# A change to a kernel

A Trainium2 kernel in raw Bass. Each change is traced through the code before it is run; then its result is given, and at the end why.

## The inputs

From the reference program:

~~~python
D_MODEL = 1024
BATCH = 1
SEQ = 1024
DEPTH = 2
GRID_W = 64
CTX_LEN = 256
MIX_WIDTH = D_MODEL
F_GROUPS = 4
F_CH = MIX_WIDTH // 2 // F_GROUPS
F_WIDTH = F_GROUPS * F_CH
H_DIFF = 4
DH = MIX_WIDTH // 2 // H_DIFF // 2
DV = 2 * DH
QK_WIDTH = H_DIFF * 2 * DH
ATT_WIDTH = H_DIFF * DV
F0 = 0
Q0 = F0 + F_WIDTH
K0 = Q0 + QK_WIDTH
V0 = K0 + QK_WIDTH
G0 = V0 + ATT_WIDTH
EVEN_IN = G0 + MIX_WIDTH
CONV_WIDTH = MIX_WIDTH
CONV_K = 3
ODD_IN = 4 * CONV_WIDTH
N_EVEN = (DEPTH + 1) // 2
N_ODD = DEPTH // 2
ROPE_BASE = 10000.0
Q_BLOCK = 128
EPS = 1e-6
ATTN_SCALE = DH ** -0.5
DEPTH_2 = 1
D_RG = D_MODEL
RG_BLOCK_W = 256
RG_BLOCKS = D_RG // RG_BLOCK_W
CONV_W = 4
RG_C = 8.0
HG_EXPAND = 128
HG_HEADS = D_MODEL // HG_EXPAND
HG_DK = HG_EXPAND
HG_DV = D_MODEL // HG_HEADS
HG_CHUNK = 32
F_MIN = 1e-30
D_FF = 4 * D_MODEL
NORM_EPS = 1e-6
SPLIT_SIZES = (D_RG, D_RG, HG_HEADS * HG_DK, HG_HEADS * HG_DK, HG_HEADS * HG_DV, HG_HEADS * HG_DV, D_MODEL, D_MODEL)
def setup_inputs(seed=0):
    out = dict(first_inputs(seed))
    for name, value in second_inputs(seed + 1).items():
        if name != "x":
            out[name + "_2"] = value
    return out
def setup_inputs(seed=0):
    import zlib
    import numpy as np
    out = dict(_drawn_inputs(seed))
    spreads = {}
    factors = {'even_q_norm': 8.0,
     'even_k_norm': 8.0,
     'even_lambda_q1': 8.0,
     'even_lambda_q2': 3.228,
     'even_subln': 6.681,
     'norm_mix_2': 7.257,
     'b_r_2': 45.131,
     'b_i_2': 35.306,
     'hg_norm_2': 24.88,
     'norm_mlp_2': 18.59,
     'norm_final_2': 7.419,
     'conv_b_2': 6.322}
    for name, (base, spread) in spreads.items():
        noise = np.random.default_rng([zlib.crc32(name.encode()), seed]).standard_normal(out[name].shape)
        drawn = base * np.exp(spread * noise) if base else spread * noise
        out[name] = __import__('jax').numpy.asarray(drawn.astype(out[name].dtype))
    for name, factor in factors.items():
        out[name] = (out[name] * factor).astype(out[name].dtype)
    return out
~~~

## The kernel

This version passes the check below. Parts that the changes do not touch are left out, as marked.

~~~python
import concourse.bass as bass
from concourse import mybir
import numpy as np
F32 = mybir.dt.float32
F32R = mybir.dt.float32r
I32 = mybir.dt.int32
ALU = mybir.AluOpType
ACT = mybir.ActivationFunctionType
AX = mybir.AxisListType
P = 128
D = 1024
N = 1024
NC = 256
NK = NC + N
KT = D // P
NT = N // P
GRID_W = 64
GROUPS = 4
HEADS = 4
DH = 64
HG_HEADS = 8
LEVELS = 7
EPS = 1e-6
LAM_INIT = 0.8 - 0.6 * float(np.exp(-0.3 * 0))
SCALE = DH ** -0.5
F_MIN = 1e-30
RG_C = 8.0
# ... lines 28 to 33 left out
HALF_ROWS = ("even_q_norm", "even_k_norm")
LAMBDAS = ("even_lambda_q1", "even_lambda_k1", "even_lambda_q2", "even_lambda_k2")
def columns_of(params):
    at, out = 0, {}
    for name, rows in params:
        out[name] = at
        at += rows
    return out, at
COL1, N1 = columns_of(PARAMS1)
COL2, N2 = columns_of(PARAMS2)
PHASES = [("four", 4), ("q", 4), ("k", 4), ("v", 4), ("g", 8), ("eo", 8), ("oi", 32), ("oo", 8),
          ("rg", 32), ("hg", 40), ("ho", 8), ("mlp", 64)]
BASE = {}
_at = 0
for _n, _c in PHASES:
    BASE[_n] = _at
    _at += _c
UNITS = _at
def shape_tables():
    ident = np.eye(P, dtype=np.float32)
    ones = np.ones((P, P), np.float32)
# ... lines 55 to 71 left out
    for lev in range(LEVELS):
        L = 1 << lev
# ... lines 74 to 80 left out
def build(nc, I, out_dram, x_scratch):
    names = {}
    def sem(name):
        if name not in names:
            names[name] = nc.alloc_semaphore(name)
        return names[name]
    base = 16512
    def at(name, offset, shape, dt=F32):
        return nc.alloc_sbuf_tensor_at(name, [P] + list(shape), dt, offset=base + offset)
    KB = 1024
    Hh = at("Hh", 0, [KT, N], F32R)
    Hl = at("Hl", 32 * KB, [KT, N], F32R)
# ... lines 93 to 97 left out
    ident, ones, blocks = basic[:, 0:P], basic[:, P:2 * P], basic[:, 2 * P:3 * P]
# ... lines 99 to 101 left out
    M = at("M", c0 + 2560, [48, 2])
# ... lines 103 to 108 left out
    ZERO = Dv[:, 24:32]
    LB = Dv[:, 32:40]
    OMLB = Dv[:, 40:48]
    SPL = Dv[:, 48:56]
    EPSC = Dv[:, 56:57]
    NLAM = Dv[:, 57:58]
    SUBG = Dv[:, 58:59]
    NSPL = Dv[:, 64:72]
# ... lines 117 to 119 left out
    Y = at("Y", y0, [KT, N])
    X = at("X", x0, [KT, N])
# ... lines 122 to 125 left out
    sq = at("sq", t0 + 17 * KB, [2, N])
# ... lines 127 to 131 left out
    AB = at("AB", x0, [NT, GROUPS, 2, P])
# ... lines 133 to 136 left out
    kT = at("kT", x0 + 16 * KB, [HEADS, NK])
# ... lines 138 to 144 left out
    prob = at("prob", 0, [2, 2, NK])
    probT = at("probT", 20 * KB, [2, 10, P])
    qs = at("qs", 30 * KB, [2, 2, P])
    acol = at("acol", 32 * KB, [2, 16])
    ocol = at("ocol", 33 * KB, [96])
    obig = at("obig", 34 * KB, [32, 2 * DH])
# ... lines 151 to 174 left out
    ho = at("ho", t0 + 44 * KB, [N])
# ... lines 176 to 180 left out
    sq2 = at("sq2", t0 + 40 * KB, [2, N])
    os_ = at("os_", t0 + 9 * KB, [2, D])
    PS = nc.alloc_psum_tensor("PS", [P, 4096], F32)
    def acc(s):
        return PS[:, s * 1024:(s + 1) * 1024]
    def bank(b, n=512, off=0):
        return PS[:, b * 512 + off:b * 512 + off + n]
    w_loaded = [sem("w_loaded0"), sem("w_loaded1")]
    raw_free = sem("raw_free")
    hi_ready, lo_ready = sem("hi_ready"), sem("lo_ready")
    w_free = sem("w_free")
    acc_ready = sem("acc_ready")
    acc_free = [sem("acc_free0"), sem("acc_free1")]
    def got(eng, i, n, b):
        eng.wait_ge(acc_ready, i * n + (b + 1))
    NORM = {"nx": 0, "nc": 1, "n1": 2, "n2": 3, "n3": 4, "n4": 5}
    SPLIT = {"eo": 0, "oo": 1, "ho": 2, "mlp": 3}
    def evacuated(eng, i, n, b):
        eng.wait_ge(acc_free[b % 2], i * (n // 2) + (b // 2 + 2))
    phase_end = sem("phase_end")
    met = {"pe": 0, "act": 0, "dve": 0}
    def rendezvous(name, eng):
        met[name] += 1
        eng.drain().then_inc(phase_end, 1)
        eng.wait_ge(phase_end, 3 * met[name])
    nW = I
    def mat(ap):
        return ap.rearrange("(k p) m -> p k m", p=P)
# ... lines 209 to 211 left out
    squares = {"eo": mat(nW["even_w_out"][0]), "oo": mat(nW["odd_w_out"][0]), "ho": mat(nW["w_out_2"][0])}
# ... lines 213 to 218 left out
        def unit_from(u, slot, dst, src):
            need = sp.snap(u + 1)
            sp.wait_ge(sem("rows_cleared"), 1)
            sp.wait_ge(lo_ready, need)
            sp.dma_start(dst, src).then_inc(w_loaded[slot], 16)
        def units(phase, n_iter, cols, m):
            n = len(cols)
            with sp.Fori(1, n_iter + 1) as i:
                for j, (off, step) in enumerate(cols):
                    col = sp.snap(i * step + (off - step))
                    unit_from(i * n + (BASE[phase] + j - n), j % 2, Wraw[:, j % 2, :, :], m[:, :, bass.ds(col, P)])
# ... lines 230 to 296 left out
    def pool_program(pool):
        def split(u, slot, tiles=KT):
            pool.wait_ge(hi_ready, u + 1)
            pool.tensor_tensor(Wlo[:, slot, 0:tiles, :], Wraw[:, slot, 0:tiles, :],
                               Whi[:, slot, 0:tiles, :].bitcast(F32), ALU.subtract).then_inc(lo_ready, 1)
        def splits(a, b):
            with pool.Fori(0, (b - a) // 2) as i:
                for s in range(2):
                    split(i * 2 + (a + s), (a + s) % 2)
# ... lines 306 to 310 left out
        with pool.Fori(0, 16) as j:
            for s in range(2):
                h, c = pool.snap(j // 4), pool.snap((j % 4) * 256 + s * 128)
                pool.wait_ge(sem("qs_free"), j * 2 + (s + 1))
                for m in range(2):
                    r = slice(64 * m, 64 * m + 64)
                    pool.tensor_copy(qs[r, s, m, :].rearrange("p (a n) -> p a n", a=1), qT[r, bass.ds(h, 1), bass.ds(c, P)]).then_inc(sem("qs_ready"), 1)
                    pool.drain()
        splits(BASE["eo"], BASE["rg"])
# ... lines 320 to 324 left out
    COPY, IDN, SQRT, SQUARE = ACT.Copy, ACT.Identity, ACT.Sqrt, ACT.Square
    def act_program(act):
        def split(u, slot, load, tiles=KT):
            act.wait_ge(w_loaded[slot], load)
            act.wait_ge(w_free, u + 1)
            act.activation(Whi[:, slot, 0:tiles, :], Wraw[:, slot, 0:tiles, :], COPY).then_inc(hi_ready, 1)
        def split_next(i, n, b, tiles=KT):
            b += 1
            if b < UNITS:
                split(i * n + b, b % 2, i * (8 * n) + 16 * (b // 2 + 1), tiles)
        def norm(tag, src, n, tiles_hi, shift, b0, after=None):
            if after:
                act.wait_ge(sem("x_final"), SPLIT[after] + 1)
            for k in range(KT):
                act.wait_ge(sem("sq_free"), KT * NORM[tag] + k + 1)
                act.activation(sq2[:, k % 2, 0:n] if tag == "n4" else sq[:, k % 2, 0:n], src[:, k, 0:n], SQUARE).then_inc(sem("sq_ready"), 1)
            act.wait_ge(sem("ssq_ready"), NORM[tag] + 1)
            act.activation(Rn[:, 0:n], bank(b0, n), SQRT, bias=EPSC, scale=1.0 / D).then_inc(sem("rms_root"), 1)
            if tiles_hi is None:
                return
            for k in range(KT):
                act.wait_ge(sem("scaled"), KT * NORM[tag] + k + 1)
                act.activation(tiles_hi[:, k, 0:n], tn[:, k % 2, 0:n], IDN, bias=shift(k)).then_inc(sem("norm_hi"), 1)
        def split_y(tag):
            for k in range(KT):
                act.activation(Hh[:, k, :], Y[:, k, :], COPY).then_inc(sem("y_hi"), 1)
        act.wait_ge(sem("p1_ready"), 1)
        act.activation(cs[:, :, 0], P1[:, COL1["c"]:COL1["c"] + 8], ACT.Silu).then_inc(sem("cs_ready"), 1)
# ... lines 353 to 370 left out
        with act.Fori(0, 2) as i:
            for s in range(2):
                split_next(i, 2, BASE["four"] + s)
                act.wait_ge(acc_ready, i * 2 + (s + 1))
                act.wait_ge(sem("uf_free"), i * 2 + (s + 1))
                act.activation(uf[:, s, :], acc(s), COPY).then_inc(acc_free[s], 1)
        tok = nW["token_dft"].rearrange("c (k p) n -> p c k n", p=P)
        with act.Fori(0, 2) as j:
# ... lines 379 to 384 left out
        for ph, n in (("q", N), ("k", NK)):
            with act.Fori(0, 2) as i:
                for s in range(2):
                    split_next(i, 2, BASE[ph] + s)
                    act.wait_ge(acc_ready, i * 2 + (BASE[ph] + s + 1))
# ... lines 390 to 400 left out
        with act.Fori(0, 2) as i:
            for s in range(2):
                split_next(i, 2, BASE["v"] + s)
                act.wait_ge(acc_ready, i * 2 + (BASE["v"] + s + 1))
                act.wait_ge(sem("vfm_free"), i * 2 + (s + 1))
                act.activation(qsq[:, 0:N], acc(s), COPY)
                act.wait_ge(sem("ctx_ready"), i * 2 + (4 + s + 1))
                act.activation(qsq[:, N:NK], bank(6, NC), COPY)
                act.drain().then_inc(acc_free[s], 1)
        act.wait_ge(sem("vfm_free"), 5)
        act.wait_ge(sem("qR_free"), 9)
        with act.Fori(0, 2) as i:
            for s in range(2):
                split_next(i, 2, BASE["g"] + s)
                act.wait_ge(acc_ready, i * 2 + (BASE["g"] + s + 1))
                act.wait_ge(sem("sg_free"), i * 2 + (s + 1))
                act.activation((qsq, qR)[s][:, 0:N], acc(s), ACT.Silu).then_inc(acc_free[s], 1)
        with act.Fori(0, 2) as i:
            for s in range(2):
                split_next(i, 2, BASE["g"] + 4 + s)
                act.wait_ge(acc_ready, i * 2 + (BASE["g"] + 4 + s + 1))
                act.activation(Y[:, i * 2 + (4 + s), :], acc(s), ACT.Silu).then_inc(acc_free[s], 1)
        rendezvous("act", act)
        def exps(i, s):
            act.wait_ge(sem("prob_free"), i + (s + 1))
            for m in range(2):
                act.wait_ge(sem("negmax"), i * 2 + (2 * s + m + 1))
                act.activation(prob[:, s, m, :], PS[:, 1536 * m:1536 * m + NK], ACT.Exp, bias=acol[:, s, 2 + m:3 + m],
                               scale=SCALE, accum_out=acol[:, s, 4 + m:5 + m]).then_inc(sem("exp_ready"), 1)
        def back(i, s):
            for g in range(3):
                n = 4 if g < 2 else 2
                act.wait_ge(sem("pt_psum"), i * 3 + (3 * s + g + 1))
                if g == 0:
                    act.wait_ge(sem("probT_free"), i + (s + 1))
                act.activation(probT[:, s, 4 * g:4 * g + n, :], bank(6 + g % 2, n * P).rearrange("p (t n) -> p t n", n=P),
                               COPY).then_inc(sem("pt_ready"), 1)
            act.wait_ge(sem("o_psum"), i + (s + 1))
            act.activation(obig[:, i + s, :], bank(7, P), IDN,
                           scale=acol[:, s, 6:7]).then_inc(sem("o_ready"), 1)
        exps(0, 0)
        with act.Fori(0, 15) as j:
            for s in (1, 0):
                exps(j * 2 + (0 if s else 2), s)
                back(j * 2, 1 - s)
        exps(30, 1)
        back(30, 0)
        back(30, 1)
        act.wait_ge(sem("ossq"), 1)
        act.activation(ocol[:, 32:64], ocol[:, 0:32], SQRT, bias=EPSC, scale=1.0 / (2 * DH)).then_inc(sem("oroot"), 1)
        rendezvous("act", act)
        act.dma_start(X[:, :, :].rearrange("p k n -> p (k n)"), x_scratch).then_inc(sem("x_back"), 16)
# ... lines 453 to 456 left out
        norm("n1", X, N, Hh, lambda k: M[:, 24 + k, 0:1], 4, "eo")
        rendezvous("act", act)
        with act.Fori(0, 8) as i:
            b = BASE["oi"]
            split_next(i, 4, b)
            act.wait_ge(acc_ready, i * 4 + (b + 1))
            act.wait_ge(sem("cgs_free"), i + 1)
            act.activation(cgs[:, :], acc(0), COPY).then_inc(acc_free[0], 1)
            split_next(i, 4, b + 1)
            split_next(i, 4, b + 2)
            act.wait_ge(acc_ready, i * 4 + (b + 3))
# ... lines 468 to 475 left out
        norm("n2", X, N, Hh, lambda k: ZERO[:, 0:1], 4, "oo")
        rendezvous("act", act)
# ... lines 478 to 547 left out
        norm("n3", X, N, Hh, lambda k: ZERO[:, 0:1], 4, "ho")
        rendezvous("act", act)
        def mlp_chunk(c, last):
            for k in range(8):
                split_next(c, 16, BASE["mlp"] + k)
                got(act, c, 16, BASE["mlp"] + k)
                act.wait_ge(sem("ut_free"), c * 8 + (k + 1))
                act.activation(ut[:, k % 2, :], acc(k % 2), ACT.Relu).then_inc(acc_free[k % 2], 1)
                act.wait_ge(sem("usq_ready"), c * 8 + (k + 1))
                act.activation(Uh[:, k, :], sq2[:, k % 2, :], COPY).then_inc(sem("uh_ready"), 1)
            for k in range(8):
                if not (last and k == 7):
                    split_next(c, 16, BASE["mlp"] + 8 + k)
        with act.Fori(0, 3) as c:
            mlp_chunk(c, False)
        mlp_chunk(3, True)
        norm("n4", X, N, None, None, 4, "mlp")
# ... lines 565 to 569 left out
    def dve_program(dve):
        stt, tt, ts = dve.scalar_tensor_tensor, dve.tensor_tensor, dve.tensor_scalar
        def norm(tag, src, n, hi, lo, gain, shift):
            dve.wait_ge(sem("rms_root"), NORM[tag] + 1)
            dve.reciprocal(Rn[:, 0:n], Rn[:, 0:n])
            dve.drain()
            for k in range(KT + 1):
                if k < KT:
                    dst = tn[:, k % 2, 0:n] if hi is not None else src[:, k, 0:n]
                    dve.drain()
                    stt(dst, src[:, k, 0:n], gain(k), Rn[:, 0:n], ALU.mult, ALU.mult).then_inc(sem("scaled"), 1)
                if k > 0 and hi is not None:
                    j = k - 1
                    dve.drain()
                    dve.wait_ge(sem("norm_hi"), KT * NORM[tag] + j + 1)
                    stt(lo[:, j, 0:n], tn[:, j % 2, 0:n], shift(j), hi[:, j, 0:n].bitcast(F32), ALU.add,
                        ALU.subtract).then_inc(sem("norm_lo"), 1)
        def split_y(tag):
            for k in range(KT):
                dve.wait_ge(sem("y_hi"), KT * SPLIT[tag] + k + 1)
                tt(Hl[:, k, :], Y[:, k, :], Hh[:, k, :].bitcast(F32), ALU.subtract).then_inc(sem("y_lo"), 1)
        def residual(tag, layer):
            with dve.Fori(0, 4) as i:
                for s in range(2):
                    got(dve, i, 2, BASE[tag] + s)
                    k = i * 2 + s
                    if layer is None:
                        tt(X[:, k, :], X[:, k, :], acc(s), ALU.add).then_inc(acc_free[s], 1)
                    else:
                        stt(X[:, k, :], acc(s), M[:, i * 2 + (gate(layer) + s), 0:1], X[:, k, :], ALU.mult,
                            ALU.add).then_inc(acc_free[s], 1)
            dve.drain().then_inc(sem("x_final"), 1)
# ... lines 602 to 684 left out
        for ph, n, dst, off in (("q", N, qT, 0), ("k", NK, kT, NC)):
# ... lines 686 to 714 left out
        def front(i, s):
            for m in range(2):
                dve.wait_ge(sem("s_psum"), i * 2 + (2 * s + m + 1))
                dve.reduce_max(acol[:, s, m:m + 1], PS[:, 1536 * m:1536 * m + NK], AX.X)
                dve.drain()
                ts(acol[:, s, 2 + m:3 + m], acol[:, s, m:m + 1], -SCALE, None, ALU.mult).then_inc(sem("negmax"), 1)
        def combine(i, s):
            dve.wait_ge(sem("exp_ready"), i * 2 + (2 * s + 2))
            dve.reciprocal(acol[:, s, 6:8], acol[:, s, 4:6])
            dve.drain()
            stt(acol[:, s, 8:9], acol[:, s, 4:5], acol[:, s, 7:8], NLAM, ALU.mult, ALU.mult)
            dve.drain()
            stt(prob[:, s, 0, :], prob[:, s, 1, :], acol[:, s, 8:9], prob[:, s, 0, :], ALU.mult, ALU.add).then_inc(sem("weights_ready"), 1)
# ... lines 728 to 735 left out
        dve.wait_ge(sem("o_ready"), 32)
# ... lines 737 to 747 left out
            dve.wait_ge(sem("osc_free"), b + 1)
# ... lines 749 to 758 left out
        rendezvous("dve", dve)
# ... lines 760 to 784 left out
        rendezvous("dve", dve)
# ... lines 786 to 825 left out
        with dve.Fori(0, 4) as i:
            for s in range(2):
# ... lines 828 to 839 left out
                for lev in range(LEVELS):
                    L = 1 << lev
# ... lines 842 to 885 left out
        rendezvous("dve", dve)
# ... lines 887 to 899 left out
        dve.drain().then_inc(sem("x_final"), 1)
        norm("n4", X, N, None, None, lambda k: P2[:, COL2["norm_final_2"] + k:COL2["norm_final_2"] + k + 1], None)
    def pe_program(pe):
        mm = pe.matmul
        def products(i, n, b, rhs, start=0, kt=KT, first=False):
            hi, lo = rhs
            slot = b % 2
            pe.wait_ge(lo_ready, i * n + (b + 3))
            pe.wait_ge(acc_free[slot], i * (n // 2) + (b // 2 + 1))
            for h in range(2):
                c = slice(h * 512, h * 512 + 512)
                out = acc(slot)[:, c]
                for k in range(kt):
                    if first and h == 0:
                        first(k)
                    mm(out, Whi[:, slot, k, :], hi[:, k, c], start=(k == 0), stop=False)
                    mm(out, Whi[:, slot, k, :], lo[:, k, c], start=False, stop=False)
                    last = mm(out, Wlo[:, slot, k, :], hi[:, k, c], start=False, stop=(k == kt - 1))
            last.then_inc(acc_ready, 1)
        def released(ins=None):
            pe.drain().then_inc(w_free, 1)
        def unit(i, n, b, rhs=(Hh, Hl), first=False):
            products(i, n, b, rhs, first=first)
            released()
        def norm_sum(tag, n, b0, ring=None):
            ring = sq if ring is None else ring
            for k in range(KT):
                pe.wait_ge(sem("sq_ready"), KT * NORM[tag] + k + 1)
                for c in range(0, n, 512):
                    w = min(512, n - c)
                    mm(PS[:, b0 * 512 + c:b0 * 512 + c + w], ones, ring[:, k % 2, c:c + w], start=(k == 0), stop=(k == KT - 1))
                pe.drain().then_inc(sem("sq_free"), 1)
            pe.drain().then_inc(sem("ssq_ready"), 1)
        for name, n in (("xs_free", 2), ("ada_free", 4), ("xt_free", 2), ("uf_free", 2), ("piece_free", 8),
                        ("vfm_free", 1), ("qs_free", 2), ("prob_free", 2), ("probT_free", 2), ("osc_free", 2),
                        ("z_free", 2), ("sq_free", 2)):
            pe.sem_inc(sem(name), n)
        pe.sem_inc(w_free, 2)
# ... lines 938 to 961 left out
        pe.wait_ge(sem("lamprod"), 1)
        mm(bank(7, 2), ones[0:64, :], small[0:64, 16:18], start=True, stop=True).then_inc(sem("lamsum"), 1)
        norm_sum("nx", N, 4)
        norm_sum("nc", NC, 6)
        rendezvous("pe", pe)
        pe.wait_ge(sem("chan_loaded"), 16)
        def chan_dft(i, s):
            pe.wait_ge(acc_free[s], i * 1 + 2)
            pe.wait_ge(sem("ab_ready"), i * 2 + (s + 1))
            for t in range(NT):
                ins = mm(bank(4 + t // 2, 256, (t % 2) * 256), uf[:, s, t * P:(t + 1) * P], chan[:, :], start=True, stop=True)
            ins.then_inc(sem("chan_psum"), 1)
            pe.drain().then_inc(sem("uf_free"), 1)
# ... lines 975 to 990 left out
        for ph in ("q", "k", "v"):
            with pe.Fori(0, 2) as i:
                for s in range(2):
                    b = BASE[ph] + s
                    products(i, 2, b, (Hh, Hl))
                    if ph != "q":
                        pe.wait_ge(sem("ctx_free"), i * 2 + (s + 1) if ph == "k" else 5)
# ... lines 998 to 1002 left out
                    released()
                    if ph != "v":
                        pe.wait_ge(sem("qsq_ready"), i * 2 + ((0 if ph == "q" else 4) + s + 1))
                        for c in range(2):
                            mm(bank(4 + c), blocks, qsq[:, c * 512:(c + 1) * 512], start=True, stop=True)
# ... lines 1008 to 1017 left out
                        pe.drain().then_inc(sem("vfm_free"), 1)
# ... lines 1019 to 1022 left out
        def scores(i, s):
            h = pe.snap(i // 8)
            pe.wait_ge(sem("qs_ready"), i * 2 + (2 * s + 2))
            for m in range(2):
                if not (isinstance(i, int) and i == 0 and s == 0):
                    pe.wait_ge(sem("exp_ready"), i * 2 + (2 * s + m - 1))
                for c in range(0, NK, 512):
                    w = min(512, NK - c)
                    ins = mm(PS[:, 1536 * m + c:1536 * m + c + w].rearrange("p (a n) -> p a n", a=1), qs[:, s, m, :],
                             kT[:, bass.ds(h, 1), c:c + w], start=True, stop=True)
                ins.then_inc(sem("s_psum"), 1)
            pe.drain().then_inc(sem("qs_free"), 1)
        def outputs(i, s):
            hc = pe.snap((i // 8) * P)
            pe.wait_ge(sem("weights_ready"), i + (s + 1))
            for g in range(3):
                first = isinstance(i, int) and i == 0 and s == 0
                if g == 1 and not first:
                    pe.wait_ge(sem("o_ready"), i + s)
                elif g == 2 or not first:
                    pe.wait_ge(sem("pt_ready"), i * 3 + (3 * s + g // 2))
                for t in range(4 * g, min(4 * g + 4, 10)):
                    ins = pe.transpose(bank(6 + g % 2, P, (t % 4) * P), prob[:, s, 0, t * P:(t + 1) * P], ident)
                ins.then_inc(sem("pt_psum"), 1)
            pe.drain().then_inc(sem("prob_free"), 1)
            pe.wait_ge(sem("pt_ready"), i * 3 + (3 * s + 3))
            for t in range(10):
                ins = mm(bank(7, P), probT[:, s, t, :], vT[:, t, bass.ds(hc, P)], start=(t == 0), stop=(t == 9))
            ins.then_inc(sem("o_psum"), 1)
            pe.drain().then_inc(sem("probT_free"), 1)
        scores(0, 0)
        scores(0, 1)
        outputs(0, 0)
        with pe.Fori(1, 16) as j:
            scores(j * 2, 0)
            outputs(j * 2 - 2, 1)
            scores(j * 2, 1)
            outputs(j * 2, 0)
        outputs(30, 1)
        for b in range(8):
# ... lines 1063 to 1066 left out
            ins.then_inc(sem("oT_psum"), 1)
            pe.drain().then_inc(sem("osc_free"), 1)
        rendezvous("pe", pe)
        def dense(ph, tag, norm_tag):
            pe.wait_ge(sem("y_lo"), KT * (SPLIT[ph] + 1))
            with pe.Fori(0, 4) as i:
                for s in range(2):
                    unit(i, 2, BASE[ph] + s)
            norm_sum(norm_tag, N, 4)
        dense("eo", "eo", "n1")
        rendezvous("pe", pe)
        with pe.Fori(0, 8) as i:
            for j in range(4):
                unit(i, 4, BASE["oi"] + j)
        rendezvous("pe", pe)
        dense("oo", "oo", "n2")
        rendezvous("pe", pe)
        with pe.Fori(0, 4) as i:
            b = BASE["rg"]
            for j in range(8):
                if j not in (4, 5):
                    unit(i, 8, b + j)
                    continue
                slot = j % 2
                pe.wait_ge(lo_ready, i * 8 + (b + j + 3))
                pe.wait_ge(acc_free[slot], i * 4 + ((b + j) // 2 + 1))
                if j == 4:
                    pe.wait_ge(sem("xcl_ready"), i * 2 + 2)
                for m in (1, 0):
                    for h in range(2):
                        c = slice(h * 512, h * 512 + 512)
                        out = (acc(slot) if m == 0 else bank(4 + 2 * slot, N))[:, c]
                        for k in range(2):
# ... lines 1100 to 1102 left out
                            last = mm(out, Wlo[:, slot, w, :], xch[:, k, c], start=False, stop=(k == 1))
                last.then_inc(acc_ready, 1)
                released()
        rendezvous("pe", pe)
        with pe.Fori(0, 4) as i:
            for s in range(2):
# ... lines 1109 to 1123 left out
                def level(lev):
                    L = 1 << lev
# ... lines 1126 to 1166 left out
        rendezvous("pe", pe)
        with pe.Fori(0, 4) as c:
            for j in range(8):
                unit(c, 16, BASE["mlp"] + j)
            for j in range(8):
                unit(c, 16, BASE["mlp"] + 8 + j, (Uh, Ul),
                     first=(lambda k: pe.wait_ge(sem("ul_ready"), c * 8 + (k + 1))) if j == 0 else False)
        norm_sum("n4", N, 4, sq2)
        pe.wait_ge(sem("scaled"), KT * (NORM["n4"] + 1))
        for t in range(NT):
            if t >= 2:
# ... lines 1178 to 1187 left out
_TABLES = ("basic", "chan_dft", "token_dft", "rope", "masks")
_INS = ["x", "ctx", "ada_w", "even_w_in", "even_w_out", "odd_w_in", "odd_w_out", "w_in_2", "w_r_2", "w_i_2",
        "w_out_2", "w_up_2", "w_down_2"] + [n for n, _ in PARAMS1] + [n for n, _ in PARAMS2]
def kernel(**inputs):
# ... lines 1192 to 1197 left out
    for name, a in named.items():
        a = np.ascontiguousarray(a)
        arrays[f"in_{name}"] = a
        aps[name] = nc.dram_tensor(f"in_{name}", a.shape, mybir.dt.from_np(a.dtype), kind="ExternalInput").ap()
    out = nc.dram_tensor("out", (1, N, D), F32, kind="ExternalOutput").ap()
    x_scratch = nc.dram_tensor("x_scratch", (P, KT * N), F32).ap()
    build(nc, aps, out, x_scratch)
    got = run_bass_kernel_spmd(nc, [arrays], core_ids=[0])
    return got.results[0]["out"]
~~~

## The check

Each version is built for the chip and then run in the instruction-level simulator with its race detector on. The run must end, and the outputs must be finite and agree with the reference within bounds. A version can fail by a data race, a semaphore race, a deadlock, NaN or inf, wrong values, a read of memory that it has not written, or a refusal by the build. The simulator fills memory that was never written with NaN and refuses most reads of bytes that still belong to an earlier tile.

## Change 1, to the kernel above

~~~diff
--- before.py
+++ after.py
@@ -188,11 +188,10 @@
     w_loaded = [sem("w_loaded0"), sem("w_loaded1")]
     raw_free = sem("raw_free")
     hi_ready, lo_ready = sem("hi_ready"), sem("lo_ready")
-    w_free = sem("w_free")
     acc_ready = sem("acc_ready")
     acc_free = [sem("acc_free0"), sem("acc_free1")]
     def got(eng, i, n, b):
-        eng.wait_ge(acc_ready, i * n + (b + 1))
+        eng.wait_ge(acc_ready, i * n + (b + 3))
     NORM = {"nx": 0, "nc": 1, "n1": 2, "n2": 3, "n3": 4, "n4": 5}
     SPLIT = {"eo": 0, "oo": 1, "ho": 2, "mlp": 3}
     def evacuated(eng, i, n, b):
@@ -311,7 +310,7 @@
         with pool.Fori(0, 16) as j:
             for s in range(2):
                 h, c = pool.snap(j // 4), pool.snap((j % 4) * 256 + s * 128)
-                pool.wait_ge(sem("qs_free"), j * 2 + (s + 1))
+                pool.wait_ge(sem("s_psum"), j * 4 + (2 * s + 1))
                 for m in range(2):
                     r = slice(64 * m, 64 * m + 64)
                     pool.tensor_copy(qs[r, s, m, :].rearrange("p (a n) -> p a n", a=1), qT[r, bass.ds(h, 1), bass.ds(c, P)]).then_inc(sem("qs_ready"), 1)
@@ -326,25 +325,27 @@
     def act_program(act):
         def split(u, slot, load, tiles=KT):
             act.wait_ge(w_loaded[slot], load)
-            act.wait_ge(w_free, u + 1)
+            act.wait_ge(acc_ready, u + 1)
             act.activation(Whi[:, slot, 0:tiles, :], Wraw[:, slot, 0:tiles, :], COPY).then_inc(hi_ready, 1)
         def split_next(i, n, b, tiles=KT):
             b += 1
             if b < UNITS:
                 split(i * n + b, b % 2, i * (8 * n) + 16 * (b // 2 + 1), tiles)
-        def norm(tag, src, n, tiles_hi, shift, b0, after=None):
-            if after:
-                act.wait_ge(sem("x_final"), SPLIT[after] + 1)
-            for k in range(KT):
+        def norm(tag, src, n, tiles_hi, shift, b0, squares=True):
+            for k in range(KT if squares else 0):
                 act.wait_ge(sem("sq_free"), KT * NORM[tag] + k + 1)
-                act.activation(sq2[:, k % 2, 0:n] if tag == "n4" else sq[:, k % 2, 0:n], src[:, k, 0:n], SQUARE).then_inc(sem("sq_ready"), 1)
-            act.wait_ge(sem("ssq_ready"), NORM[tag] + 1)
+                act.activation(sq[:, k % 2, 0:n], src[:, k, 0:n], SQUARE).then_inc(sem("sq_ready"), 1)
+            act.wait_ge(sem("sq_free"), KT * (NORM[tag] + 1) + 2)
             act.activation(Rn[:, 0:n], bank(b0, n), SQRT, bias=EPSC, scale=1.0 / D).then_inc(sem("rms_root"), 1)
             if tiles_hi is None:
                 return
             for k in range(KT):
                 act.wait_ge(sem("scaled"), KT * NORM[tag] + k + 1)
                 act.activation(tiles_hi[:, k, 0:n], tn[:, k % 2, 0:n], IDN, bias=shift(k)).then_inc(sem("norm_hi"), 1)
+        def square(i, n, b, k, s, tag):
+            evacuated(act, i, n, b)
+            act.wait_ge(sem("sq_free"), k + (KT * NORM[tag] + 1))
+            act.activation((sq2 if tag == "n4" else sq)[:, s, :], X[:, k, :], SQUARE).then_inc(sem("sq_ready"), 1)
         def split_y(tag):
             for k in range(KT):
                 act.activation(Hh[:, k, :], Y[:, k, :], COPY).then_inc(sem("y_hi"), 1)
@@ -371,7 +372,7 @@
         with act.Fori(0, 2) as i:
             for s in range(2):
                 split_next(i, 2, BASE["four"] + s)
-                act.wait_ge(acc_ready, i * 2 + (s + 1))
+                got(act, i, 2, s)
                 act.wait_ge(sem("uf_free"), i * 2 + (s + 1))
                 act.activation(uf[:, s, :], acc(s), COPY).then_inc(acc_free[s], 1)
         tok = nW["token_dft"].rearrange("c (k p) n -> p c k n", p=P)
@@ -386,7 +387,7 @@
             with act.Fori(0, 2) as i:
                 for s in range(2):
                     split_next(i, 2, BASE[ph] + s)
-                    act.wait_ge(acc_ready, i * 2 + (BASE[ph] + s + 1))
+                    got(act, i, 2, BASE[ph] + s)
                     act.activation(qsq[:, 0:N], acc(s), SQUARE)
                     if ph == "k":
                         act.wait_ge(sem("ctx_ready"), i * 2 + (s + 1))
@@ -401,7 +402,7 @@
         with act.Fori(0, 2) as i:
             for s in range(2):
                 split_next(i, 2, BASE["v"] + s)
-                act.wait_ge(acc_ready, i * 2 + (BASE["v"] + s + 1))
+                got(act, i, 2, BASE["v"] + s)
                 act.wait_ge(sem("vfm_free"), i * 2 + (s + 1))
                 act.activation(qsq[:, 0:N], acc(s), COPY)
                 act.wait_ge(sem("ctx_ready"), i * 2 + (4 + s + 1))
@@ -412,40 +413,45 @@
         with act.Fori(0, 2) as i:
             for s in range(2):
                 split_next(i, 2, BASE["g"] + s)
-                act.wait_ge(acc_ready, i * 2 + (BASE["g"] + s + 1))
+                got(act, i, 2, BASE["g"] + s)
                 act.wait_ge(sem("sg_free"), i * 2 + (s + 1))
                 act.activation((qsq, qR)[s][:, 0:N], acc(s), ACT.Silu).then_inc(acc_free[s], 1)
         with act.Fori(0, 2) as i:
             for s in range(2):
                 split_next(i, 2, BASE["g"] + 4 + s)
-                act.wait_ge(acc_ready, i * 2 + (BASE["g"] + 4 + s + 1))
+                got(act, i, 2, BASE["g"] + 4 + s)
                 act.activation(Y[:, i * 2 + (4 + s), :], acc(s), ACT.Silu).then_inc(acc_free[s], 1)
         rendezvous("act", act)
-        def exps(i, s):
-            act.wait_ge(sem("prob_free"), i + (s + 1))
-            for m in range(2):
-                act.wait_ge(sem("negmax"), i * 2 + (2 * s + m + 1))
-                act.activation(prob[:, s, m, :], PS[:, 1536 * m:1536 * m + NK], ACT.Exp, bias=acol[:, s, 2 + m:3 + m],
-                               scale=SCALE, accum_out=acol[:, s, 4 + m:5 + m]).then_inc(sem("exp_ready"), 1)
-        def back(i, s):
-            for g in range(3):
-                n = 4 if g < 2 else 2
-                act.wait_ge(sem("pt_psum"), i * 3 + (3 * s + g + 1))
-                if g == 0:
-                    act.wait_ge(sem("probT_free"), i + (s + 1))
-                act.activation(probT[:, s, 4 * g:4 * g + n, :], bank(6 + g % 2, n * P).rearrange("p (t n) -> p t n", n=P),
-                               COPY).then_inc(sem("pt_ready"), 1)
-            act.wait_ge(sem("o_psum"), i + (s + 1))
-            act.activation(obig[:, i + s, :], bank(7, P), IDN,
-                           scale=acol[:, s, 6:7]).then_inc(sem("o_ready"), 1)
-        exps(0, 0)
+        def exps(i, s, m):
+            if m == 0:
+                act.wait_ge(sem("o_psum"), i + (s + 1))
+            act.wait_ge(sem("negmax"), i * 2 + (2 * s + m + 1))
+            act.activation(prob[:, s, m, :], PS[:, 1536 * m:1536 * m + NK], ACT.Exp, bias=acol[:, s, 2 + m:3 + m],
+                           scale=SCALE, accum_out=acol[:, s, 4 + m:5 + m]).then_inc(sem("exp_ready"), 1)
+        def weights_out(i, s, g):
+            n = 4 if g < 2 else 2
+            act.wait_ge(sem("pt_psum"), i * 3 + (3 * s + g + 1))
+            act.activation(probT[:, s, 4 * g:4 * g + n, :], bank(6 + g % 2, n * P).rearrange("p (t n) -> p t n", n=P),
+                           COPY).then_inc(sem("pt_ready"), 1)
+        def output_out(i, s):
+            act.wait_ge(sem("o_psum"), i + (s + 3))
+            act.activation(obig[:, i + s, :], bank(7, P), IDN, scale=acol[:, s, 6:7]).then_inc(sem("o_ready"), 1)
+        def tile_pair(i, s, back):
+            exps(i, s, 0)
+            weights_out(back, 1 - s, 0)
+            weights_out(back, 1 - s, 1)
+            exps(i, s, 1)
+            weights_out(back, 1 - s, 2)
+            output_out(back, 1 - s)
+        exps(0, 0, 0)
+        exps(0, 0, 1)
         with act.Fori(0, 15) as j:
-            for s in (1, 0):
-                exps(j * 2 + (0 if s else 2), s)
-                back(j * 2, 1 - s)
-        exps(30, 1)
-        back(30, 0)
-        back(30, 1)
+            tile_pair(j * 2, 1, j * 2)
+            tile_pair(j * 2 + 2, 0, j * 2)
+        tile_pair(30, 1, 30)
+        for g in range(3):
+            weights_out(30, 1, g)
+        output_out(30, 1)
         act.wait_ge(sem("ossq"), 1)
         act.activation(ocol[:, 32:64], ocol[:, 0:32], SQRT, bias=EPSC, scale=1.0 / (2 * DH)).then_inc(sem("oroot"), 1)
         rendezvous("act", act)
@@ -454,17 +460,17 @@
         with act.Fori(0, 4) as i:
             for s in range(2):
                 split_next(i, 2, BASE["eo"] + s)
-        norm("n1", X, N, Hh, lambda k: M[:, 24 + k, 0:1], 4, "eo")
-        rendezvous("act", act)
+                square(i, 2, BASE["eo"] + s, i * 2 + s, s, "n1")
+        norm("n1", X, N, Hh, lambda k: M[:, 24 + k, 0:1], 4, squares=False)
         with act.Fori(0, 8) as i:
             b = BASE["oi"]
             split_next(i, 4, b)
-            act.wait_ge(acc_ready, i * 4 + (b + 1))
+            got(act, i, 4, b)
             act.wait_ge(sem("cgs_free"), i + 1)
             act.activation(cgs[:, :], acc(0), COPY).then_inc(acc_free[0], 1)
             split_next(i, 4, b + 1)
             split_next(i, 4, b + 2)
-            act.wait_ge(acc_ready, i * 4 + (b + 3))
+            got(act, i, 4, b + 2)
             act.wait_ge(sem("osg_free"), i + 1)
             act.activation(sg[:, :], acc(0), ACT.Silu).then_inc(acc_free[0], 1)
             split_next(i, 4, b + 3)
@@ -473,8 +479,8 @@
         with act.Fori(0, 4) as i:
             for s in range(2):
                 split_next(i, 2, BASE["oo"] + s)
-        norm("n2", X, N, Hh, lambda k: ZERO[:, 0:1], 4, "oo")
-        rendezvous("act", act)
+                square(i, 2, BASE["oo"] + s, i * 2 + s, s, "n2")
+        norm("n2", X, N, Hh, lambda k: ZERO[:, 0:1], 4, squares=False)
         with act.Fori(0, 4) as i:
             b = BASE["rg"]
             for m in range(2):
@@ -545,8 +551,8 @@
         with act.Fori(0, 4) as i:
             for s in range(2):
                 split_next(i, 2, BASE["ho"] + s)
-        norm("n3", X, N, Hh, lambda k: ZERO[:, 0:1], 4, "ho")
-        rendezvous("act", act)
+                square(i, 2, BASE["ho"] + s, i * 2 + s, s, "n3")
+        norm("n3", X, N, Hh, lambda k: ZERO[:, 0:1], 4, squares=False)
         def mlp_chunk(c, last):
             for k in range(8):
                 split_next(c, 16, BASE["mlp"] + k)
@@ -558,10 +564,12 @@
             for k in range(8):
                 if not (last and k == 7):
                     split_next(c, 16, BASE["mlp"] + 8 + k)
+                if last:
+                    square(c, 16, BASE["mlp"] + 8 + k, k, k % 2, "n4")
         with act.Fori(0, 3) as c:
             mlp_chunk(c, False)
         mlp_chunk(3, True)
-        norm("n4", X, N, None, None, 4, "mlp")
+        norm("n4", X, N, None, None, 4, squares=False)
         for t in range(NT):
             act.wait_ge(sem("out_psum"), t + 1)
             if t >= 2:
@@ -598,7 +606,7 @@
                     else:
                         stt(X[:, k, :], acc(s), M[:, i * 2 + (gate(layer) + s), 0:1], X[:, k, :], ALU.mult,
                             ALU.add).then_inc(acc_free[s], 1)
-            dve.drain().then_inc(sem("x_final"), 1)
+            dve.drain()
         for name, n in (("m_ready", 4), ("ab_ready", 1), ("fourier_free", 1), ("qR_free", 1), ("ctx_free", 1),
                         ("v_out", 1), ("sg_free", 2), ("oT_free", 2), ("cgs_free", 1), ("osg_free", 1),
                         ("scan_done", 2), ("ru_free", 1), ("head_done", 1), ("ut_free", 2)):
@@ -714,7 +722,7 @@
         rendezvous("dve", dve)
         def front(i, s):
             for m in range(2):
-                dve.wait_ge(sem("s_psum"), i * 2 + (2 * s + m + 1))
+                dve.wait_ge(sem("s_psum"), i * 2 + (2 * s + m + 5))
                 dve.reduce_max(acol[:, s, m:m + 1], PS[:, 1536 * m:1536 * m + NK], AX.X)
                 dve.drain()
                 ts(acol[:, s, 2 + m:3 + m], acol[:, s, m:m + 1], -SCALE, None, ALU.mult).then_inc(sem("negmax"), 1)
@@ -756,7 +764,6 @@
         dve.wait_ge(sem("x_back"), 16)
         residual("eo", 0)
         norm("n1", X, N, Hh, Hl, lambda k: A1[:, k:k + 1], lambda k: M[:, 24 + k, 0:1])
-        rendezvous("dve", dve)
         dve.memset(up[:, :], 0.0)
         cw = COL1["odd_conv_w"]
         dve.drain()
@@ -782,7 +789,6 @@
         split_y("oo")
         residual("oo", 1)
         norm("n2", X, N, Hh, Hl, lambda k: P1[:, COL1["norm_mix_2"] + k:COL1["norm_mix_2"] + k + 1], lambda k: ZERO[:, 0:1])
-        rendezvous("dve", dve)
         dve.memset(xp[:, :], 0.0)
         dve.drain().then_inc(sem("xp_free"), 1)
         with dve.Fori(0, 4) as i:
@@ -883,7 +889,7 @@
         split_y("ho")
         residual("ho", None)
         norm("n3", X, N, Hh, Hl, lambda k: P2[:, COL2["norm_mlp_2"] + k:COL2["norm_mlp_2"] + k + 1], lambda k: ZERO[:, 0:1])
-        rendezvous("dve", dve)
+        dve.drain()
         with dve.Fori(0, 4) as c:
             for k in range(8):
                 b = BASE["mlp"] + k
@@ -897,7 +903,7 @@
                 got(dve, c, 16, BASE["mlp"] + 8 + k)
                 tt(X[:, k, :], X[:, k, :], acc(k % 2), ALU.add).then_inc(acc_free[k % 2], 1)
             dve.drain()
-        dve.drain().then_inc(sem("x_final"), 1)
+        dve.drain()
         norm("n4", X, N, None, None, lambda k: P2[:, COL2["norm_final_2"] + k:COL2["norm_final_2"] + k + 1], None)
     def pe_program(pe):
         mm = pe.matmul
@@ -916,25 +922,25 @@
                     mm(out, Whi[:, slot, k, :], lo[:, k, c], start=False, stop=False)
                     last = mm(out, Wlo[:, slot, k, :], hi[:, k, c], start=False, stop=(k == kt - 1))
             last.then_inc(acc_ready, 1)
-        def released(ins=None):
-            pe.drain().then_inc(w_free, 1)
         def unit(i, n, b, rhs=(Hh, Hl), first=False):
             products(i, n, b, rhs, first=first)
-            released()
-        def norm_sum(tag, n, b0, ring=None):
-            ring = sq if ring is None else ring
+        def norm_sum(tag, n, b0, k, s, start=False, stop=False):
+            ring = sq2 if tag == "n4" else sq
+            pe.wait_ge(sem("sq_ready"), k + (KT * NORM[tag] + 1))
+            for c in range(0, n, 512):
+                w = min(512, n - c)
+                ins = mm(PS[:, b0 * 512 + c:b0 * 512 + c + w], ones, ring[:, s, c:c + w], start=start, stop=stop)
+            ins.then_inc(sem("sq_free"), 1)
+        def norm_sums(tag, n, b0):
             for k in range(KT):
-                pe.wait_ge(sem("sq_ready"), KT * NORM[tag] + k + 1)
-                for c in range(0, n, 512):
-                    w = min(512, n - c)
-                    mm(PS[:, b0 * 512 + c:b0 * 512 + c + w], ones, ring[:, k % 2, c:c + w], start=(k == 0), stop=(k == KT - 1))
-                pe.drain().then_inc(sem("sq_free"), 1)
-            pe.drain().then_inc(sem("ssq_ready"), 1)
+                norm_sum(tag, n, b0, k, k % 2, k == 0, k == KT - 1)
+        def h_tile(tag):
+            return lambda k: pe.wait_ge(sem("norm_lo"), KT * NORM[tag] + k + 1)
         for name, n in (("xs_free", 2), ("ada_free", 4), ("xt_free", 2), ("uf_free", 2), ("piece_free", 8),
-                        ("vfm_free", 1), ("qs_free", 2), ("prob_free", 2), ("probT_free", 2), ("osc_free", 2),
+                        ("vfm_free", 1), ("s_psum", 4), ("o_psum", 2), ("osc_free", 2),
                         ("z_free", 2), ("sq_free", 2)):
             pe.sem_inc(sem(name), n)
-        pe.sem_inc(w_free, 2)
+        pe.sem_inc(acc_ready, 2)
         pe.sem_inc(acc_free[0], 1)
         pe.sem_inc(acc_free[1], 1)
         pe.wait_ge(sem("const_loaded"), 16)
@@ -961,8 +967,8 @@
         pe.wait_ge(sem("m_ready"), 24 + 4)
         pe.wait_ge(sem("lamprod"), 1)
         mm(bank(7, 2), ones[0:64, :], small[0:64, 16:18], start=True, stop=True).then_inc(sem("lamsum"), 1)
-        norm_sum("nx", N, 4)
-        norm_sum("nc", NC, 6)
+        norm_sums("nx", N, 4)
+        norm_sums("nc", NC, 6)
         rendezvous("pe", pe)
         pe.wait_ge(sem("chan_loaded"), 16)
         def chan_dft(i, s):
@@ -992,15 +998,15 @@
             with pe.Fori(0, 2) as i:
                 for s in range(2):
                     b = BASE[ph] + s
-                    products(i, 2, b, (Hh, Hl))
                     if ph != "q":
+                        pe.wait_ge(lo_ready, i * 2 + (b + 3))
                         pe.wait_ge(sem("ctx_free"), i * 2 + (s + 1) if ph == "k" else 5)
                         for k in range(KT):
                             mm(bank(6, NC), Whi[:, s, k, :], Hch[:, k, :], start=(k == 0), stop=False)
                             mm(bank(6, NC), Whi[:, s, k, :], Hcl[:, k, :], start=False, stop=False)
                             ins = mm(bank(6, NC), Wlo[:, s, k, :], Hch[:, k, :], start=False, stop=(k == KT - 1))
                         ins.then_inc(sem("ctx_ready"), 1)
-                    released()
+                    products(i, 2, b, (Hh, Hl))
                     if ph != "v":
                         pe.wait_ge(sem("qsq_ready"), i * 2 + ((0 if ph == "q" else 4) + s + 1))
                         for c in range(2):
@@ -1020,45 +1026,48 @@
             for s in range(2):
                 unit(i, 2, BASE["g"] + s)
         rendezvous("pe", pe)
-        def scores(i, s):
+        def scores(i, s, m, first=False):
             h = pe.snap(i // 8)
             pe.wait_ge(sem("qs_ready"), i * 2 + (2 * s + 2))
-            for m in range(2):
-                if not (isinstance(i, int) and i == 0 and s == 0):
-                    pe.wait_ge(sem("exp_ready"), i * 2 + (2 * s + m - 1))
-                for c in range(0, NK, 512):
-                    w = min(512, NK - c)
-                    ins = mm(PS[:, 1536 * m + c:1536 * m + c + w].rearrange("p (a n) -> p a n", a=1), qs[:, s, m, :],
-                             kT[:, bass.ds(h, 1), c:c + w], start=True, stop=True)
-                ins.then_inc(sem("s_psum"), 1)
-            pe.drain().then_inc(sem("qs_free"), 1)
-        def outputs(i, s):
+            if not first:
+                pe.wait_ge(sem("exp_ready"), i * 2 + (2 * s + m - 1))
+            for c in range(0, NK, 512):
+                w = min(512, NK - c)
+                ins = mm(PS[:, 1536 * m + c:1536 * m + c + w].rearrange("p (a n) -> p a n", a=1), qs[:, s, m, :],
+                         kT[:, bass.ds(h, 1), c:c + w], start=True, stop=True)
+            ins.then_inc(sem("s_psum"), 1)
+        def turn(i, s, g, first=False):
+            if g == 0:
+                pe.wait_ge(sem("weights_ready"), i + (s + 1))
+            if g == 1 and not first:
+                pe.wait_ge(sem("o_ready"), i + s)
+            elif g == 2 or (g == 0 and not first):
+                pe.wait_ge(sem("pt_ready"), i * 3 + (3 * s + g // 2))
+            for t in range(4 * g, min(4 * g + 4, 10)):
+                ins = pe.transpose(bank(6 + g % 2, P, (t % 4) * P), prob[:, s, 0, t * P:(t + 1) * P], ident)
+            ins.then_inc(sem("pt_psum"), 1)
+        def output(i, s):
             hc = pe.snap((i // 8) * P)
-            pe.wait_ge(sem("weights_ready"), i + (s + 1))
-            for g in range(3):
-                first = isinstance(i, int) and i == 0 and s == 0
-                if g == 1 and not first:
-                    pe.wait_ge(sem("o_ready"), i + s)
-                elif g == 2 or not first:
-                    pe.wait_ge(sem("pt_ready"), i * 3 + (3 * s + g // 2))
-                for t in range(4 * g, min(4 * g + 4, 10)):
-                    ins = pe.transpose(bank(6 + g % 2, P, (t % 4) * P), prob[:, s, 0, t * P:(t + 1) * P], ident)
-                ins.then_inc(sem("pt_psum"), 1)
-            pe.drain().then_inc(sem("prob_free"), 1)
             pe.wait_ge(sem("pt_ready"), i * 3 + (3 * s + 3))
             for t in range(10):
                 ins = mm(bank(7, P), probT[:, s, t, :], vT[:, t, bass.ds(hc, P)], start=(t == 0), stop=(t == 9))
             ins.then_inc(sem("o_psum"), 1)
-            pe.drain().then_inc(sem("probT_free"), 1)
-        scores(0, 0)
-        scores(0, 1)
-        outputs(0, 0)
+        def tile_pair(i, s, back, first=False):
+            scores(i, s, 0)
+            turn(back, 1 - s, 0, first)
+            turn(back, 1 - s, 1, first)
+            scores(i, s, 1)
+            turn(back, 1 - s, 2, first)
+            output(back, 1 - s)
+        scores(0, 0, 0, True)
+        scores(0, 0, 1, True)
+        tile_pair(0, 1, 0, True)
         with pe.Fori(1, 16) as j:
-            scores(j * 2, 0)
-            outputs(j * 2 - 2, 1)
-            scores(j * 2, 1)
-            outputs(j * 2, 0)
-        outputs(30, 1)
+            tile_pair(j * 2, 0, j * 2 - 2)
+            tile_pair(j * 2, 1, j * 2)
+        for g in range(3):
+            turn(30, 1, g)
+        output(30, 1)
         for b in range(8):
             pe.wait_ge(sem("osc_ready"), b + 1)
             pe.wait_ge(sem("oT_free"), b + 1)
@@ -1068,24 +1077,26 @@
             pe.drain().then_inc(sem("osc_free"), 1)
         rendezvous("pe", pe)
         def dense(ph, tag, norm_tag):
-            pe.wait_ge(sem("y_lo"), KT * (SPLIT[ph] + 1))
-            with pe.Fori(0, 4) as i:
-                for s in range(2):
-                    unit(i, 2, BASE[ph] + s)
-            norm_sum(norm_tag, N, 4)
+            unit(0, 2, BASE[ph], first=lambda k: pe.wait_ge(sem("y_lo"), KT * SPLIT[ph] + k + 1))
+            unit(0, 2, BASE[ph] + 1)
+            norm_sum(norm_tag, N, 4, 0, 0, start=True)
+            with pe.Fori(1, 4) as i:
+                unit(i, 2, BASE[ph])
+                norm_sum(norm_tag, N, 4, i * 2 - 1, 1)
+                unit(i, 2, BASE[ph] + 1)
+                norm_sum(norm_tag, N, 4, i * 2, 0)
+            norm_sum(norm_tag, N, 4, 7, 1, stop=True)
         dense("eo", "eo", "n1")
-        rendezvous("pe", pe)
         with pe.Fori(0, 8) as i:
             for j in range(4):
-                unit(i, 4, BASE["oi"] + j)
+                unit(i, 4, BASE["oi"] + j, first=h_tile("n1") if j == 0 else False)
         rendezvous("pe", pe)
         dense("oo", "oo", "n2")
-        rendezvous("pe", pe)
         with pe.Fori(0, 4) as i:
             b = BASE["rg"]
             for j in range(8):
                 if j not in (4, 5):
-                    unit(i, 8, b + j)
+                    unit(i, 8, b + j, first=h_tile("n2") if j == 0 else False)
                     continue
                 slot = j % 2
                 pe.wait_ge(lo_ready, i * 8 + (b + j + 3))
@@ -1102,7 +1113,6 @@
                             mm(out, Whi[:, slot, w, :], xcl[:, k, c], start=False, stop=False)
                             last = mm(out, Wlo[:, slot, w, :], xch[:, k, c], start=False, stop=(k == 1))
                 last.then_inc(acc_ready, 1)
-                released()
         rendezvous("pe", pe)
         with pe.Fori(0, 4) as i:
             for s in range(2):
@@ -1164,14 +1174,18 @@
                 ins.then_inc(sem("hossq"), 1)
         rendezvous("pe", pe)
         dense("ho", "ho", "n3")
-        rendezvous("pe", pe)
-        with pe.Fori(0, 4) as c:
+        def mlp_chunk(c, last):
             for j in range(8):
-                unit(c, 16, BASE["mlp"] + j)
+                unit(c, 16, BASE["mlp"] + j, first=h_tile("n3") if j == 0 else False)
             for j in range(8):
                 unit(c, 16, BASE["mlp"] + 8 + j, (Uh, Ul),
                      first=(lambda k: pe.wait_ge(sem("ul_ready"), c * 8 + (k + 1))) if j == 0 else False)
-        norm_sum("n4", N, 4, sq2)
+                if last and j:
+                    norm_sum("n4", N, 4, j - 1, (j - 1) % 2, start=(j == 1))
+        with pe.Fori(0, 3) as c:
+            mlp_chunk(c, False)
+        mlp_chunk(3, True)
+        norm_sum("n4", N, 4, 7, 1, stop=True)
         pe.wait_ge(sem("scaled"), KT * (NORM["n4"] + 1))
         for t in range(NT):
             if t >= 2:
~~~

### Trace

1. Hunks in diff order.
- Semaphores: `w_free` goes; `got` waits for `b + 3` on `acc_ready`.
- Pool: the `qs` refill waits on `s_psum` at `j * 4 + (2 * s + 1)` in place of `qs_free`.
- Act: `split` waits on `acc_ready`; `norm` loses `x_final` and `ssq_ready` and uses `sq_free`; `square` is new; plain waits become `got`.
- Act attention: `prob_free` and `probT_free` give way to `o_psum`; order changes to `tile_pair`.
- Act dense phases and MLP: squares join the unit loops; three rendezvous go.
- DVE: `front` waits for `+ 5`; `x_final` and three rendezvous go.
- PE: `released` goes, `norm_sum` is per tile, starting credits are `s_psum` 4, `o_psum` 2, `acc_ready` 2; the context products move ahead of `products`.
- PE attention: `scores` splits per `m`, `turn` and `output` are separate. Dense phases interleave `norm_sum`; `h_tile` waits on `norm_lo`.

2. Is `acc_ready` a sound release for the weight slots? `pe.sem_inc(acc_ready, 2)` gives 2, and each unit adds 1 on its last matmul. `split(u)` waits for u + 1. For u = 2 that is 3, so unit 0 has finished; for u = 100 it is 101, so units 0 to 98 have finished, and slot u % 2 was last read by u - 2. The Trainium skill on TensorE states that matmuls complete in program order, so the increment also covers earlier reads. `got` for unit b needs b + 3 = 2 + (b + 1). Act calls `split_next` for b before `got` for b, and needs only unit b - 1, so no cycle arises.

3. Do the moved context products stay covered? They read `Whi` and `Wlo` of slot s after `pe.wait_ge(lo_ready, i * 2 + (b + 3))`, the same count as in `products`. They precede the unit's `acc_ready` increment, so the slot cannot be refilled early. Bank 6 is guarded by `ctx_free` in the k phase. In the v phase the constant 5 guards only its first use; the later uses depend on the omitted transposing lines, which are partly left out.

4. Do the first norms count correctly? `sq_free` starts at 2. For "nx", eight increments give 10, and Act waits for `KT * (0 + 1) + 2` = 10. For "nc" it waits for 18 = 2 + 16. The increment is on the last matmul of the tile, and completion in program order covers both column chunks.

5. Attention, `qs` refill. Let T = 2j + s. The pool waits for `s_psum` >= 2T + 1. `s_psum` starts at 4, and each `scores(i, s, m)` adds 1. Tile T reuses slot s, last read by tile T - 2. Both halves of that tile are done at 4 + 2(T - 1) = 2T + 2. Old code: `qs_free` started at 2 and needed T + 1, so T - 1 whole tiles were finished. The new value is one short. Is it absorbed somewhere?
- T = 0: waits 1, credit 4. Nothing was read.
- T = 1: waits 3, credit 4. Nothing was read.
- T = 2: waits 5. The value 5 means `scores(0, 0, 0)` finished; `scores(0, 0, 1)` may still be reading `qs[:, 0, 1, :]`.
- T = 3: waits 7, which is `scores(0, 1, 0)` finished.
- T = 31: waits 63. Tile 29 is complete only at 64.

6. Does the pool perhaps touch only the finished half? The loop `for m in range(2)` has a single wait before it. The m = 0 copy writes `qs[0:64, s, 0, :]`, which is released. The m = 1 copy writes `qs[64:128, s, 1, :]`, and the pending matmul takes all 128 partitions of `qs[:, s, 1, :]` as its stationary operand. The two overlap. `pool.drain()` orders pool work only, and no PE completion is waited for between the copies.

7. Does any other edge hold the pool? Its attention loop waits on nothing but `s_psum`. For T = 2, PE issues `scores(0, 0, 0, True)` then `scores(0, 0, 1, True)`; the second increments to 6, which the pool does not require. For T = 3 it is worse: `tile_pair(0, 1, 0, True)` runs `scores(0, 1, 0)`, reaching 7, then `turn` 0, which waits on `weights_ready`. The pool is free to overwrite slot 1, m = 1 with tile 3 before `scores(0, 1, 1)` starts. That gives both an unordered access and queries of a wrong tile. The `qs_ready` wait of tile 1 (2T + 2 = 4) is already met and protects nothing.

8. The remaining attention counts. `front` needs 4 + 2T + m + 1, matching. `exps(T, 0)` waits `o_psum` >= T + 1, which with credit 2 means output T - 2 is done, so `prob` is free. `weights_out(T)` follows `exps(T + 1, 0)`, which waited for output T - 1, so `probT` is free; the tail for tile 31 follows `tile_pair(30, 1, 30)`, whose `output_out` of tile 30 covers output 29. `output_out` waits T + 3, matching. In `turn`, bank 6 waits for `pt_ready` 3T and then 3T + 1, and bank 7 waits for `o_ready` T.

9. Could attention deadlock before that? PE now holds `scores(T + 1, m = 1)` until `turn(T, 0)` has `weights_ready` of T. If DVE ran the whole `front` of T + 1 before `combine` of T, they would wait on each other. The DVE order is left out, so this stays open; the T = 2 collision precedes such a stop, since `scores(0, 0, 0)` and `scores(0, 0, 1)` have no such wait.

10. Later phases, briefly. `square` waits `evacuated`, e.g. for b = BASE["eo"], i = 0: b//2 + 2, one above the count `products` needs, so the residual tile is written. PE sums tiles 0 through 7 with slots 0, 1 alternating, start on the first and stop on the last. `Hh` is rewritten only after `scaled`, behind `rms_root` and the final `sq_free`, behind all dense products. Rendezvous removals are matched on three engines, at n1, n2 and n3. Whether `up` and `xp` alias something live is left out.

11. Weighing. The weight release, norms and dense phases count out. The `qs` refill released one half early is unordered on every schedule and is the earliest fault found, at tile 2 against `scores(0, 0, 1)`. Wrong values would follow from the same fault, but the race detector should meet the unordered write first. An order-dependent deadlock is only possible. The forecast is a data race on `qs`.

Verdict before the run: it fails with a data race (chance of passing: 4 in 100).

### Result

The version failed with a data race.

~~~text
RaceCondition: Single-core race (core 0)
WRITE(qs_86) without proper synchronization with prior op READ(qs_86) which is PE instruction #2061, but this WRITE is only synchronized with PE instructions through #2058.
Prior Instruction I-5282 :  PE Matmult out=[dt.float32@PS_set+2560:[[4096, 128], [1, 256]]] in=[dt.float32@kT_77_set+1024:[[5120, 128], [1, 256]], dt.float32@qs_86_set+128:[[512, 128], [1, 128]]] start_tensor_calc=True stop_tensor_calc=True tile_size=(128, 128) tile_position=(0, 0)  update:S[s_psum]++1
Current Instruction I-909 :  PL TensorCopy out=[dt.float32@qs_86_set+32896:[[512, 64], [1, 128]]] in=[dt.float32@qT_76_set:R[Pool_tmp_914][[4096, 64], [1, 128]]]  update:S[qs_ready]++1
~~~

## Trying a fix

Step 5 found this, with steps 6 and 7. The write at `qs_86_set+32896` is partition 64, slot 0, m = 1. Prior PE #2061 closes `scores(0, 0, 1)`; the wait for 5 covers only #2058. The pool's count must be 2T + 2, which covers both halves.

~~~diff
--- before.py
+++ after.py
@@ -311,5 +311,5 @@
             for s in range(2):
                 h, c = pool.snap(j // 4), pool.snap((j % 4) * 256 + s * 128)
-                pool.wait_ge(sem("s_psum"), j * 4 + (2 * s + 1))
+                pool.wait_ge(sem("s_psum"), j * 4 + (2 * s + 2))
                 for m in range(2):
                     r = slice(64 * m, 64 * m + 64)
~~~

Tile 2 now waits for 6 and tile 31 for 64, so both halves of tile T - 2 are finished. Tiles 0 and 1 need 2 and 4, within the credit of 4. The wait closes no cycle: PE issues those scores before any wait for tile T's queries. What remains is the left-out DVE order of `front` and `combine`, and aliases of `up` and `xp` after the dropped rendezvous. A pass is likely. Chance of passing: 87 in 100.

The patched version failed with a data race.

~~~text
RaceCondition: Single-core race (core 0)
WRITE(up_93) without proper synchronization with prior op READ(tn_69) which is DVE instruction #447, but this WRITE is only synchronized with DVE instructions through #446.
Prior Instruction I-3236 : DVE TensorScalarPtr wait:S[norm_hi]>=24 out=[dt.float32r@Hl_50_set+7168:[[8192, 128], [1, 1024]]] in=[dt.float32@tn_69_set+1024:[[2048, 128], [1, 1024]], dt.float32@M_57_set+62:[[96, 128], [1, 1]], dt.float32@Hh_49_set+7168:[[8192, 128], [1, 1024]]] op0=AluOpType.add reverse0=False op1=AluOpType.subtract reverse1=False apply_transpose=False is_tensor_scalar_addr=False is_scalar_tensor_tensor=True is_tensor_tensor_scan=False negate_second_output=False  update:S[norm_lo]++1
Current Instruction I-3237 : DVE Memset out=[dt.float32@up_93_set:[[1026, 128], [1, 1026]]] mode=Const constant=0 
~~~

### A second try, on top of the first

The race on `qs` is gone; the first patch closed it, and a second fault that it hid now shows. Prior I-3236, DVE #447, is the last `stt` of `norm("n1", ...)`: `norm_hi` >= 24 is 8 * 2 + 7 + 1, so j = 7, reading `tn[:, 1, :]`. Current I-3237 is `dve.memset(up[:, :], 0.0)`, synchronized only through #446. The `up` allocation is left out, but the message shows it overlapping `tn`. Change 1 removed the DVE `rendezvous`, whose `eng.drain()` separated the two. After n3 the change put `dve.drain()` in that place; after n1 and n2 it put nothing. A drain before the memset is needed. The `xp` memset after n2 lost the same drain, and whether `xp` overlaps `tn` there is left out, so both get one.

~~~diff
--- before.py
+++ after.py
@@ -765,4 +765,5 @@
         residual("eo", 0)
         norm("n1", X, N, Hh, Hl, lambda k: A1[:, k:k + 1], lambda k: M[:, 24 + k, 0:1])
+        dve.drain()
         dve.memset(up[:, :], 0.0)
         cw = COL1["odd_conv_w"]
@@ -790,4 +791,5 @@
         residual("oo", 1)
         norm("n2", X, N, Hh, Hl, lambda k: P1[:, COL1["norm_mix_2"] + k:COL1["norm_mix_2"] + k + 1], lambda k: ZERO[:, 0:1])
+        dve.drain()
         dve.memset(xp[:, :], 0.0)
         dve.drain().then_inc(sem("xp_free"), 1)
~~~

Each drain lets the last `stt` finish reading `tn` before the memset. Act's reads of `tn` are covered by the eight `norm_hi` waits, and PE's reads of `sq` by `rms_root`. A drain takes no semaphore and no space, so no count moves. Act and PE enter the next phase behind `norm_lo` through `h_tile`. The remaining risk is a left-out buffer that another engine reuses without the dropped rendezvous. A pass is likely. Chance of passing: 84 in 100.

The patched version passed the check.

The run confirms both repairs in the simulator; the patched version was not run on a chip. The drain before the `up` memset cures that race, and the meeting of the three engines stays out. The second try calls a drain needed; some order is, and a wait on DVE for the `norm_lo` increment of the last `stt` would give it too. Whether a chip would meet this race, a write behind a read on one engine, is not shown by the messages. The one before `xp` rests on left-out lines, was not tested alone and may be more order than needed. The last forecast puts Act behind `norm_lo`, but in the `oi` phase the first `split_next(i, 4, b)` comes before `got(act, i, 4, b)`, so that split is not; what Act does after that `got` is.

## Why change 1 failed

A slot may be refilled only after its last reader has finished. The rule is in the code: `qs_free`, raised after both halves, protected the refill before the change.

The second rule is that a `rendezvous` carries a drain as well as a meeting. Where it goes and a later instruction on that engine touches bytes that the drain kept apart, some order has to take its place, such as a drain, or a wait on the earlier instruction's semaphore.

A chip would be exposed to the first fault too. At T = 3 the pool passes at 7 while `scores(0, 1, 1)` stands behind `turn`, which awaits `weights_ready`, so tile 3's queries can replace tile 1's (not run). The Trainium skill treats engines as unordered without a semaphore.

The trace in hindsight. Steps 5 to 7 decided the first fault, and they hold. Step 10 matched the removed rendezvous on three engines but did not count the drain inside each; it left open what `up` overlaps, and the second message answers that: `tn`.

Step 9's possible deadlock did not occur: the patched version keeps the new attention order and passed, so the left-out DVE order does not stop it. Step 3's left-out lines showed no failure in that run either. Whether `xp` overlaps anything live is not shown by the messages. Step 11 rightly called `qs` the earliest fault found, which did not make it the last. Its statement that the norms and dense phases count out speaks of counts only and passes over the same drain.

To carry over. When a per-tile release semaphore is replaced by one that counts parts of a tile, recompute the wait with its starting credit so that every write into the slot comes after the last read of its bytes. A refill that writes all parts behind a single wait needs the count of the last part. When a barrier is removed, check which later accesses it had ordered, on the same engine as well as between engines, and that each still has an order.
